# A change to a kernel

A Trainium2 kernel in Tile for eight cores. Each change is traced through the code before it is run; then its result is given, and at the end why.

## The inputs

From the reference program:

~~~python
D_MODEL = 1024
BATCH = 1
SEQ = 512
DEPTH = 2
D_MIX = 1024
MLA_HEADS = 8
QK_NOPE = 64
QK_ROPE = 32
QK_HEAD = QK_NOPE + QK_ROPE
V_HEAD = 64
Q_LORA = 384
KV_LORA = 256
MLA_WIDTH = MLA_HEADS * V_HEAD
ROPE_THETA = 10000.0
Q_BLOCK = 128
POOL_WINDOWS = (2, 4, 8, 16)
POOL_GROUPS = len(POOL_WINDOWS)
POOL_WIDTH = D_MIX - MLA_WIDTH
POOL_GROUP_DIM = POOL_WIDTH // POOL_GROUPS
D_IN = Q_LORA + KV_LORA + QK_ROPE + POOL_WIDTH
D_FF = 2816
EPS = 1e-6
kernel_name = "hybrid_mla_pool_macaron_encoder"
_drawn_inputs = setup_float32
def setup_float32(seed: int = 0) -> dict:
    key = jax.random.key(0)
    ks = jax.random.split(key, 20)
    f32 = jnp.float32
    def w(k, shape, fan_in):
        return jax.random.normal(k, shape, f32) * (fan_in ** -0.5)
    def gain(k, shape):
        return 1.0 + 0.02 * jax.random.normal(k, shape, f32)
    return {
        "x": jax.random.normal(ks[0], (BATCH, SEQ, D_MODEL), f32),
        "ffn1_norm": gain(ks[1], (DEPTH, D_MODEL)),
        "ffn1_w_gu": w(ks[2], (DEPTH, D_MODEL, 2 * D_FF), D_MODEL),
        "ffn1_w_down": w(ks[3], (DEPTH, D_FF, D_MODEL), D_FF),
        "mix_norm": gain(ks[4], (DEPTH, D_MODEL)),
        "w_in": w(ks[5], (DEPTH, D_MODEL, D_IN), D_MODEL),
        "q_lat_norm": gain(ks[6], (DEPTH, Q_LORA)),
        "kv_lat_norm": gain(ks[7], (DEPTH, KV_LORA)),
        "w_uq": w(ks[8], (DEPTH, Q_LORA, MLA_HEADS * QK_HEAD), Q_LORA),
        "w_uk": w(ks[9], (DEPTH, KV_LORA, MLA_HEADS * QK_NOPE), KV_LORA),
        "w_uv": w(ks[10], (DEPTH, KV_LORA, MLA_HEADS * V_HEAD), KV_LORA),
        "q_norm": gain(ks[11], (DEPTH, QK_HEAD)),
        "k_norm": gain(ks[12], (DEPTH, QK_HEAD)),
        "w_pool": w(ks[13], (DEPTH, POOL_GROUPS, POOL_GROUP_DIM, POOL_GROUP_DIM), POOL_GROUP_DIM),
        "pool_scale": gain(ks[14], (DEPTH, POOL_WIDTH)),
        "w_out": w(ks[15], (DEPTH, D_MIX, D_MODEL), D_MIX),
        "ffn2_norm": gain(ks[16], (DEPTH, D_MODEL)),
        "ffn2_w_gu": w(ks[17], (DEPTH, D_MODEL, 2 * D_FF), D_MODEL),
        "ffn2_w_down": w(ks[18], (DEPTH, D_FF, D_MODEL), D_FF),
    }
def setup_float32(seed=0):
    import zlib
    import numpy as np
    out = dict(_drawn_inputs(seed))
    spreads = {}
    factors = {'ffn1_norm': 4.879,
     'mix_norm': 3.926,
     'q_lat_norm': 8.0,
     'kv_lat_norm': 8.0,
     'q_norm': 8.0,
     'k_norm': 8.0,
     'pool_scale': 4.023,
     'ffn2_norm': 6.246}
    for name, (base, spread) in spreads.items():
        noise = np.random.default_rng([zlib.crc32(name.encode()), seed]).standard_normal(out[name].shape)
        drawn = base * np.exp(spread * noise) if base else spread * noise
        out[name] = __import__('jax').numpy.asarray(drawn.astype(out[name].dtype))
    for name, factor in factors.items():
        out[name] = (out[name] * factor).astype(out[name].dtype)
    return out
def setup_inputs():
    return {k: jnp.asarray(v).astype(jnp.bfloat16) for k, v in setup_float32(0).items()}
~~~

## The kernel

This version passes the check below. Parts that the changes do not touch are left out, as marked.

~~~python
import numpy as np
import ml_dtypes
import concourse.bass as bass
from concourse import mybir
ALL = ("core_a", "core_b", "hbm")
BF = mybir.dt.bfloat16
F32 = mybir.dt.float32
F16 = mybir.dt.float16
I32 = mybir.dt.int32
ACT = mybir.ActivationFunctionType
ALU = mybir.AluOpType
AX = mybir.AxisListType
GROUPS = [list(range(8))]
EPS = 1e-6
HID = 352
LAT = {"P": 0.2, "V": 0.13, "S": 0.2}
# ... lines 17 to 33 left out
def _band_table():
    out = np.zeros((8, 128, 5, 128), np.float32)
    for core in range(8):
# ... lines 37 to 39 left out
        for i in range(512):
            lo, hi = max(i - left, 0), min(i + right + 1, 512)
            full[lo:hi, i] = 1.0 / (hi - lo)
# ... lines 43 to 46 left out
class Ev:
    def __init__(self):
        self.t = None
class Sched:
    def __init__(self):
        self.free = {"P": 0.0, "V": 0.0, "S": 0.0}
        self.threads = []
        self.n = 0
    def spawn(self, gen, t, prio=0):
        ev = Ev()
        self.n += 1
        self._next({"gen": gen, "prio": prio, "n": self.n, "ev": ev}, t, None)
        return ev
    def _next(self, th, t, eng):
        self.now = t + LAT.get(eng, 0.0)
        try:
            th["req"] = th["gen"].send(eng)
        except StopIteration:
            th["ev"].t = self.now
            return
        if isinstance(th["req"], tuple):
            th["req"], th["sp"] = {th["req"][0]: th["req"][1]}, th["req"][2] if len(th["req"]) > 2 else 0
        else:
            th["sp"] = 0
        same = eng == "P" and isinstance(th["req"], dict) and "P" in th["req"]
        th["t"] = t if same else self.now
        self.threads.append(th)
    def run(self):
        while self.threads:
            best = None
            for th in self.threads:
                r = th["req"]
                if isinstance(r, Ev):
                    if r.t is None:
                        continue
                    key = (max(th["t"], r.t), -1, 0, th["n"])
                    eng = None
                elif isinstance(r, float):
                    key, eng = (th["t"] + r, -1, 0, th["n"]), None
                else:
                    eng = min(r, key=lambda e: max(th["t"], self.free[e]) + r[e])
                    key = (max(th["t"], self.free[eng]), th["sp"], th["prio"], th["n"])
                if best is None or key < best[0]:
                    best = (key, th, eng)
            key, th, eng = best
            self.threads.remove(th)
            if eng is None:
                self._next(th, key[0], None)
            else:
                end = key[0] + th["req"][eng]
                self.free[eng] = end
                self._next(th, end, eng)
def kernel(tc, ins, outs):
    nc = tc.nc
    v, s, pe, sp = nc.vector, nc.scalar, nc.tensor, nc.sync
    out = outs[0]
    ident_d = nc.inline_tensor(np.eye(128).astype(ml_dtypes.bfloat16), name="ident_tab")
    rope_d = nc.inline_tensor(_rope_table(), name="rope_tab")
    band_d = nc.inline_tensor(_band_table(), name="band_tab")
    sc = Sched()
    with (
        tc.sbuf_pool(name="const", bufs=1) as cp,
        tc.sbuf_pool(name="wts", bufs=1) as wp,
        tc.sbuf_pool(name="act", bufs=2) as ap,
        tc.sbuf_pool(name="st", bufs=2) as stp,
        tc.psum_pool(name="ps", bufs=1) as pp,
    ):
        def bank(tag, dtype=F32, shape=None):
# ... lines 115 to 137 stand in the diff
        wdn = [wp.tile([128, 3, 1024], BF, name=f"wdn{i}") for i in range(3)]
        for w in wgu:
            nc.gpsimd.memset(w[:, :, :, HID:384], 0.0)
        def load_gu(f):
            l, key = f // 2, ("ffn1", "ffn2")[f % 2]
            src = ins[key + "_w_gu"][l].rearrange("(c p) n -> p c n", p=128)
            for cc in range(4):
                for h in range(2):
                    sp.dma_start(
                        out=wgu[f % 3][:, cc * 2 : cc * 2 + 2, h, 0:HID],
                        in_=src[:, cc * 2 : cc * 2 + 2, bass.ds(pid * HID + h * 2816, HID)],
                    )
        def load_dn(f):
            l, key = f // 2, ("ffn1", "ffn2")[f % 2]
            dsrc = ins[key + "_w_down"][l]
            for t in range(2):
                sp.dma_start(out=wdn[f % 3][:, t, :], in_=dsrc[t * 128 : t * 128 + 128, :])
            sp.dma_start(out=wdn[f % 3][0:96, 2, :], in_=dsrc[256:352, :])
        rope = cp.tile([128, 4, 64], F32, name="rope")
        band = cp.tile([128, 5, 128], BF, name="band")
        mixw = [{}, {}]
        def load_mix(l):
            m = mixw[l]
            m["uqb"] = wp.tile([128, 3, 96], BF, name=f"wuqb{l}")
            sp.dma_start(out=m["uqb"][:], in_=ins["w_uq"][l].rearrange("(t p) n -> p t n", p=128))
            m["ukvb"] = wp.tile([128, 2, 128], BF, name=f"wukvb{l}")
            sp.dma_start(out=m["ukvb"][:, :, 0:64], in_=ins["w_uk"][l].rearrange("(t p) n -> p t n", p=128))
            sp.dma_start(out=m["ukvb"][:, :, 64:128], in_=ins["w_uv"][l].rearrange("(t p) n -> p t n", p=128))
            m["latg"] = wp.tile([128, 5], BF, name=f"latg{l}")
            sp.dma_start(out=m["latg"][:, 0:3], in_=ins["q_lat_norm"][l].rearrange("(t p) -> p t", p=128))
            sp.dma_start(out=m["latg"][:, 3:5], in_=ins["kv_lat_norm"][l].rearrange("(t p) -> p t", p=128))
            m["qkb"] = wp.tile([128, 2, 96], BF, name=f"qkgb{l}")
            sp.dma_start(out=m["qkb"][:, 0, :], in_=ins["q_norm"][l].partition_broadcast(128))
            sp.dma_start(out=m["qkb"][:, 1, :], in_=ins["k_norm"][l].partition_broadcast(128))
            m["pool"] = wp.tile([128, 64], BF, name=f"wpool{l}")
            sp.dma_start(out=m["pool"][:], in_=ins["w_pool"][l, 0])
            m["psb"] = wp.tile([128, 1], BF, name=f"psb{l}")
            sp.dma_start(out=m["psb"][64:128, :], in_=ins["pool_scale"][l].unsqueeze(1))
            m["out"] = wp.tile([128, 1024], BF, name=f"wout{l}")
            sp.dma_start(out=m["out"][0:64, :], in_=ins["w_out"][l, bass.ds(pid * 64, 64), :])
# ... lines 178 to 191 stand in the diff
        load_mix(0)
        load_gu(1)
        load_dn(1)
        load_gu(2)
        load_dn(2)
        load_mix(1)
        def prep_mix(l):
            m = mixw[l]
            E = lambda dv, ds: {"V": dv, "S": ds}
            def ev(e, dst, src, scale=None):
                if e == "S":
                    s.activation(dst, src, ACT.Copy, scale=1.0 if scale is None else scale)
                elif scale is None:
                    v.tensor_copy(dst, src)
                else:
                    v.tensor_scalar(dst, src, scale, None, ALU.mult)
            lg = wp.tile([128, 5], F32, name=f"latgf{l}")
            ev((yield E(0.07, 0.2)), lg[:], m["latg"][:])
            m["uq"] = wp.tile([128, 3, 128], F16, name=f"wuq{l}")
            m["ukv"] = wp.tile([128, 2, 128], F16, name=f"wukv{l}")
            for t in range(3):
                ev((yield E(0.15, 0.2)), m["uq"][:, t, 0:96], m["uqb"][:, t, :], lg[:, t : t + 1])
            for t in range(2):
                ev((yield E(0.15, 0.2)), m["ukv"][:, t, :], m["ukvb"][:, t, :], lg[:, 3 + t : 4 + t])
            ev((yield E(0.1, 0.2)), m["uq"][:, :, 96:112], m["uq"][:, :, 80:96])
            ev((yield E(0.1, 0.2)), m["uq"][:, :, 112:128], m["uq"][:, :, 64:80])
            m["ps"] = wp.tile([128, 1], F32, name=f"pscale{l}")
            ev((yield E(0.07, 0.2)), m["ps"][64:128, :], m["psb"][64:128, :])
            g = wp.tile([128, 2, 96], F32, name=f"qkg{l}")
            ev((yield E(0.15, 0.2)), g[:, 0, :], m["qkb"][:, 0, :], 1.0 / 16)
            ev((yield E(0.15, 0.2)), g[:, 1, :], m["qkb"][:, 1, :], float(np.sqrt(96.0)))
            tab = wp.tile([128, 4, 256], F32, name=f"qktab{l}")
            for i, o_pe, o_n in ((0, 64, 0), (1, 128, 192)):
                bc = lambda a, b: g[:, i, a:b].unsqueeze(1).to_broadcast([128, 4, b - a])
                yield ("V", 0.35)
                v.tensor_copy(tab[:, :, o_n : o_n + 64], bc(0, 64))
                yield ("V", 0.25)
                v.tensor_tensor(tab[:, :, o_pe : o_pe + 32], rope[:, :, 0:32], bc(64, 96), ALU.mult)
                yield ("V", 0.15)
                v.tensor_tensor(tab[:, :, o_pe + 32 : o_pe + 48], rope[:, :, 32:48], bc(80, 96), ALU.mult)
                yield ("V", 0.15)
                v.tensor_tensor(tab[:, :, o_pe + 48 : o_pe + 64], rope[:, :, 48:64], bc(64, 80), ALU.mult)
            m["tab"] = tab
        def rsqrt(val, n, o):
            y = stp.tile([128, n], I32, tag=f"rs0_{n}", bufs=4, name="rs0")
            yield ("V", 0.08)
            v.tensor_scalar(y[:], val.bitcast(I32), -0.5, float(0x5F1FFFF9), ALU.mult, ALU.add)
            y = y[:].bitcast(F32)
            for it, (k0, k1) in enumerate(((-0.703952253, 0.703952253 * 2.38924456), (-0.5, 1.5))):
                a = stp.tile([128, n], F32, tag=f"rsa_{n}", bufs=4, name="rsa")
                b = stp.tile([128, n], F32, tag=f"rsb_{n}", bufs=4, name="rsb")
                y1 = stp.tile([128, n], F32, tag=f"rsy_{n}_{it}", bufs=4, name="rsy")
                yield ("V", 0.08)
                v.tensor_tensor(a[:], y, y, ALU.mult)
                yield ("V", 0.08)
                v.scalar_tensor_tensor(b[:], a[:], k0, val, ALU.mult, ALU.mult)
                yield ("V", 0.08)
                v.scalar_tensor_tensor(y1[:], b[:], k1, y, ALU.add, ALU.mult)
                y = y1[:]
            o[0] = y
        def broadcast(dst, src, stream, **pat):
            with tc.collective(replica_groups=GROUPS, shared_outs=[dst], sems=1, stream=stream) as cc:
                (sem,) = cc.sems
                inc = cc.remote_dma_broadcast_einops(dst, src, remote_sem=sem, **pat)
                cc.wait_inc(sem, inc, acquire=[dst])
        def copy(e, dst, src, **kw):
            if e == "S":
                s.activation(dst, src, ACT.Copy, **kw)
            else:
                v.tensor_copy(dst, src)
        xT, xa = {}, {}
        def norm_gather(j, kind, l):
            x = xT[j]
            sq = ap.tile([128, 8, 16], BF, tag=f"sq{j}", bufs=1, name="sq")
            yield ("S", 0.2)
            s.activation(sq[:], x[:], ACT.Square)
            xg = ap.tile([128, 8, 16], F32, tag=f"xg{j}", bufs=1, name="xg")
            g = gains[:, kind, l, :].unsqueeze(2).to_broadcast([128, 8, 16])
            def gained():
                yield gready
                yield ("V", 0.2)
                v.tensor_tensor(xg[:], x[:], g, ALU.mult)
            sc.spawn(gained(), sc.now - 0.15, -1)
            ps = bank(f"a{j}", F32, [128, 16])
            yield ("P", 0.25, -2)
            for c in range(8):
                pe.matmul(ps[:], lhsT=ones[:], rhs=sq[:, c, :], start=(c == 0), stop=(c == 7))
            val = stp.tile([128, 16], F32, tag="val", bufs=4, name="val")
            yield ("V", 0.08)
            v.tensor_scalar(val[:], ps[:], 1.0 / 1024, EPS, ALU.mult, ALU.add)
            o = [None]
            yield from rsqrt(val[:], 16, o)
            xn = ap.tile([128, 8, 16], F16, tag=f"xn{j}", bufs=2, name="xn")
            yield ("V", 0.2)
# ... lines 286 to 294 stand in the diff
                e = yield (eng or {"S": 0.48, "V": 0.6})
                src = ps[:].rearrange("p c (S r) -> p S c r", r=16)
                copy(e, part[:, :, hf * 4 : hf * 4 + 4, :], src)
            for hf in range(2):
                ps = bank(("a", "b")[hf] + str(j), F32, [128, 4, 128])
                yield ("P", dur * 4, pr)
                for c in range(4):
                    mm(ps[:, c, :], hf * 4 + c)
                evs.append(sc.spawn(evac(ps, hf, None), sc.now))
            yield evs[0]
# ... lines 305 to 324 stand in the diff
            w, x = wgu[f % 3], xa[j]
            gp, up = bank(f"a{j}", F32, [128, 3, 128]), bank(f"b{j}", F32, [128, 3, 128])
            th = ap.tile([128, 3, 128], F32, tag="th", bufs=3, name="th")
            sg = ap.tile([128, 3, 128], F32, tag="sg", bufs=3, name="sg")
            h = ap.tile([128, 3, 128], F16, tag=f"h{j}", bufs=1, name="h")
            def silu(t0, t1):
                n = t1 - t0
                yield ("S", 0.05 + 0.105 * n)
                s.activation(th[:, t0:t1], gp[:, t0:t1], ACT.Tanh, scale=0.5)
                yield ("V", 0.06 + 0.135 * n)
                v.scalar_tensor_tensor(sg[:, t0:t1], th[:, t0:t1], 1.0, gp[:, t0:t1], ALU.add, ALU.mult)
                yield ("V", 0.06 + 0.135 * n)
                v.scalar_tensor_tensor(h[:, t0:t1], sg[:, t0:t1], 1.0 / 32, up[:, t0:t1], ALU.mult, ALU.mult)
            evs = []
            for t in range(3):
                for hh, ps in ((0, gp), (1, up)):
                    yield ("P", 0.53, pr)
                    for c in range(8):
# ... lines 343 to 349 stand in the diff
                if t == 1:
                    evs.append(sc.spawn(silu(0, 2), sc.now))
                if t == 2:
                    evs.append(sc.spawn(silu(2, 3), sc.now))
            yield evs[0]
            yield evs[1]
            if j == 1 and f % 2 == 0:
                pgo[f // 2].t = sc.now
            def mm(ps, c):
                for t in range(3):
                    k = 128 if t < 2 else 96
                    pe.matmul(
                        ps,
                        lhsT=wdn[f % 3][0:k, t, c * 128 : c * 128 + 128],
                        rhs=h[0:k, t, :],
# ... lines 365 to 371 stand in the diff
            d = {"front": [Ev() for _ in range(4)], "prow_ev": [Ev() for _ in range(4)]}
            d["prow"] = wp.tile([128, 4, 128], F16, name=f"prow{l}")
            d["qT"] = wp.tile([128, 4, 128], F16, name=f"qT{l}")
            d["kT"] = wp.tile([128, 4, 128], F16, name=f"kT{l}")
            d["vb"] = wp.tile([128, 4, 66], F16, name=f"vb{l}")
            d["qk"] = wp.tile([128, 4, 2, 97], F16, name=f"qk{l}")
            nc.gpsimd.memset(d["kT"][96:97, :, :], -1.0)
            nc.gpsimd.memset(d["vb"][:, :, 64:65], 1.0)
# ... lines 380 to 433 stand in the diff
            tq = ap.tile([128, 256], F32, tag="tq", bufs=4, name="tq")
            def sumsq(col, lo, hi):
                junk = ap.tile([128, 96], BF, tag="junk", bufs=4, name="junk")
                yield ("S", 0.25)
                s.activation(junk[:, 0 : hi - lo], ph[:, lo:hi], ACT.Square, accum_out=ss[:, col : col + 1])
            def gainrope():
                yield ("V", 0.34)
                v.tensor_tensor(tq[:], ph[:, 0:256], m["tab"][:, j, :], ALU.mult)
                pv = tq[:, 64:192].rearrange("p (a b) -> p a b", a=2)
                yield ("V", 0.1)
                v.tensor_tensor(pv[:, :, 0:32], pv[:, :, 0:32], pv[:, :, 32:64], ALU.add)
            t0 = sc.now
            eq = [sc.spawn(sumsq(*a), t0) for a in ((1, 128, 160), (2, 192, 256), (0, 0, 96))]
            val = stp.tile([128, 3], F32, tag="val3", bufs=4, name="val3")
            tt = stp.tile([128, 4], F32, tag="tt", bufs=4, name="tt")
            yield ("V", 0.08)
            v.tensor_tensor(tt[:, 0:2], ph[:, 320:322], epsc[:], ALU.add)
            yield ("V", 0.08)
            v.tensor_copy(val[:, 1:2], tt[:, 1:2])
            eg = sc.spawn(gainrope(), sc.now)
            ep = sc.spawn(prow(), sc.now)
            for e in eq:
                yield e
            yield ("V", 0.08)
            v.scalar_tensor_tensor(tt[:, 2:3], ss[:, 1:2], tt[:, 1:2], ss[:, 2:3], ALU.mult, ALU.add)
            yield ("V", 0.08)
            v.scalar_tensor_tensor(val[:, 0:1], tt[:, 0:1], EPS, ss[:, 0:1], ALU.mult, ALU.add)
            yield ("V", 0.08)
            v.scalar_tensor_tensor(val[:, 2:3], tt[:, 1:2], 96.0 * EPS, tt[:, 2:3], ALU.mult, ALU.add)
            o = [None]
            yield from rsqrt(val[:], 3, o)
            r = o[0]
            qk = d["qk"]
            yield eg
            def kscale():
                yield ("V", 0.08)
                v.scalar_tensor_tensor(tt[:, 3:4], r[:, 2:3], tt[:, 1:2], r[:, 1:2], ALU.mult, ALU.mult)
                yield ("V", 0.08)
                v.tensor_scalar(qk[:, j, 1, 64:96], tq[:, 128:160], tt[:, 3:4], None, ALU.mult)
            ek = sc.spawn(kscale(), sc.now)
            def vscale():
                yield ("S", 0.2)
                s.activation(d["vb"][:, j, 0:64], ph[:, 256:320], ACT.Copy, scale=r[:, 1:2])
            def qscale():
                yield ("V", 0.1)
                v.tensor_scalar(qk[:, j, 0, 0:96], tq[:, 0:96], r[:, 0:1], None, ALU.mult)
            eqs = sc.spawn(qscale(), sc.now)
            yield ("S", 0.2)
            s.activation(qk[:, j, 1, 0:64], tq[:, 192:256], ACT.Copy, scale=r[:, 2:3])
            evv = sc.spawn(vscale(), sc.now)
# ... lines 484 to 486 left out
            pt = bank(f"b{j}", F16, [96, 2, 128])
            yield ("P", 0.14, 1)
            pe.transpose(pt[:, 1, :], qk[:, j, 1, 0:96], id16[:])
            pe.transpose(pt[:, 0, :], qk[:, j, 0, 0:96], id16[:])
            yield ("S", 0.16)
            s.activation(d["kT"][0:96, j, :], pt[:, 1, :], ACT.Copy)
            yield ("V", 0.12)
            v.tensor_copy(d["qT"][0:96, j, :], pt[:, 0, :])
            yield evv
        def attend(l, j):
            m, d = mixw[l], mx[l]
            qk, qT, kT, vb, prow = d["qk"], d["qT"], d["kT"], d["vb"], d["prow"]
            ay = ap.tile([128, 128], F16, tag=f"ay{j}", bufs=1, name="ay")
            def pool():
                pm = bank(f"b{j}", F32, [128, 128])
                terms = [(j, 0 if j == 0 else (2 if j == 3 else 1))]
                if j < 3:
                    terms.append((j + 1, 3))
                if j > 0:
                    terms.append((j - 1, 4))
                yield ("P", 0.2, 3)
                for n, (jj, b) in enumerate(terms):
                    pe.matmul(pm[:], lhsT=prow[:, jj, :], rhs=band[:, b, :], start=(n == 0), stop=(n == len(terms) - 1))
                mxd = ap.tile([128, 128], F16, tag="mxd", bufs=4, name="mxd")
                yield ("S", 0.16)
                s.activation(mxd[:], pm[:], ACT.Copy)
                py = bank(f"b{j}", F32, [128, 128])
                yield ("P", 0.07, 3)
                pe.matmul(py[64:128, :], lhsT=m["pool"][:], rhs=mxd[:], start=True, stop=True)
                yield ("S", 0.25)
                s.activation(ay[64:128, :], py[64:128, :], ACT.Copy, scale=m["ps"][64:128, :])
            pd = sc.spawn(pool(), sc.now, 3)
            ps = bank(f"a{j}", F32, [128, 512])
            yield ("P", 0.27, 2)
            pe.matmul(ps[:], lhsT=qT[0:96, j, :], rhs=kT[0:96, :, :], start=True, stop=True)
            yield ("V", 0.6)
            v.tensor_reduce(qk[:, j, 0, 96:97], ps[:], AX.X, ALU.max)
            pt = bank(f"a{j}", F16, [97, 128])
            yield ("P", 0.07, 1)
            pe.transpose(pt[:], qk[:, j, 0, :], id16[:])
            yield ("V", 0.1)
            v.tensor_copy(qT[96:97, j, :], pt[96:97, :])
            yield pd
            st = bank(f"b{j}", F32, [128, 4, 128])
            yield ("P", 0.27, 1)
            for t in range(4):
                pe.matmul(st[:, t, :], lhsT=kT[0:97, t, :], rhs=qT[0:97, j, :], start=True, stop=True)
            pT = ap.tile([128, 4, 128], F16, tag=f"pT{j}", bufs=1, name="pT")
            yield ("S", 0.48)
            s.activation(pT[:], st[:], ACT.Exp, scale=16.0)
            po = bank(f"a{j}", F32, [128, 65])
            yield ("P", 0.15, 1)
            for t in range(4):
                pe.matmul(po[:], lhsT=pT[:, t, :], rhs=vb[:, t, 0:65], start=(t == 0), stop=(t == 3))
            rc = stp.tile([128, 1], F32, tag="rc", bufs=4, name="rc")
            yield ("V", 0.07)
            v.reciprocal(rc[:], po[:, 64:65])
            av = ap.tile([128, 64], F16, tag="av", bufs=4, name="av")
            yield ("V", 0.12)
            v.tensor_scalar(av[:], po[:, 0:64], rc[:], None, ALU.mult)
            pa = bank(f"a{j}", F16, [64, 128])
            yield ("P", 0.07, 1)
            pe.transpose(pa[:], av[:], id16[:])
            yield ("V", 0.12)
            v.tensor_copy(ay[0:64, :], pa[:])
            def mm(dst, c):
                pe.matmul(dst, lhsT=m["out"][:, c * 128 : c * 128 + 128], rhs=ay[:], start=True, stop=True)
            yield from evac_reduce(j, mm, 0.07, id16, 4)
        gready = Ev()
# ... lines 556 to 561 stand in the diff
            v.memset(epsc[:, 1:2], EPS)
            gps = bank("b0", BF, [128, 48])
            yield ("P", 0.1)
            pe.transpose(gps[:], gsrc[:], ident[0:48, 0:48])
# ... lines 566 to 590 stand in the diff
                yield from front(l, j)
                mx[l]["front"][j].t = sc.now
# ... lines 593 to 599 stand in the diff
            yield ("P", 0.1)
            pe.transpose(pt[:], xo[:].rearrange("p r c -> p (r c)"), ident[:])
            xr = ap.tile([128, 128], BF, tag=f"xr{j}", bufs=1, name="xr")
            yield ("V", 0.12)
            v.tensor_copy(xr[:], pt[:])
            fin = ap.tile([128, 8, 128], BF, tag=f"fin{j}", bufs=1, name="fin")
            broadcast(fin[:], xr[:], f"ag{j}", repeat="R p f -> S p R f")
            sp.dma_start(
                out=out[0, j * 128 : j * 128 + 128, :].rearrange("(R r) (c d) -> (r c) R d", r=16, c=8),
                in_=fin[:],
            )
        def reload():
            for e in mx[0]["front"]:
                yield e
# ... lines 614 to 619 stand in the diff
        ET = mybir.EngineType
# ... lines 621 to 627 stand in the diff
~~~

## The check

Each version is built for the chip and then run in the instruction-level simulator with its race detector on. The run must end, and the outputs must be finite and agree with the reference within bounds. A version can fail by a data race, a semaphore race, a deadlock, NaN or inf, wrong values, a read of memory that it has not written, or a refusal by the build. The simulator fills memory that was never written with NaN and refuses most reads of bytes that still belong to an earlier tile. Tile gives a tile its slot at its first write; tiles of one tag take their slots in the order in which the code first writes them, while other ready work may be reordered; a deadlock over slots is found when the kernel is built. The race detector takes semaphore waits and drains, with what follows from them, as order. Queue order serves between TensorE's matmuls and transposes, except in the row-tile case below; on another engine it does not order a compute instruction's write after an earlier compute instruction's read, whatever the distance. It also counts as data races, when nothing orders them, two engines on one PSUM bank and 32-partition quadrant, reads included; two matmuls from different row tiles of one tiling mode into one bank and quadrant; and two Pool instructions in which different Q7 cores both read or both write the same 16 partitions, the cores being counted from each operand's start partition. A wait on an engine's compute instruction covers its earlier compute instructions. Most reads of SBUF or PSUM bytes last written under another tensor's name are refused, padding included.

## Change 1, to the kernel above

~~~diff
--- before.py
+++ after.py
@@ -115,23 +115,21 @@
             return pp.tile(shape or [128, 512], dtype, tag=tag, bufs=1, name="bk" + tag)
         ident = cp.tile([128, 128], BF, name="ident")
         s.dma_start(out=ident[:], in_=ident_d[:, :])
-        pid = nc.sync.partition_id()
-        x0 = cp.tile([128, 4, 128], BF, name="x0")
-        for j in range(4):
-            sp.dma_start(
-                out=x0[:, j, :],
-                in_=ins["x"][0, bass.ds(pid * 16 + 128 * j, 16), :].rearrange("r (c d) -> (r c) d", c=8),
-            )
+        xrow = [ap.tile([128, 1024], BF, tag=f"fin{j}", bufs=1, name=f"xrow{j}") for j in range(4)]
+        sp.dma_start(out=xrow[0][:], in_=ins["x"][0, 0:128, :])
         gsrc = cp.tile([48, 128], BF, name="gsrc")
         for n, key in enumerate(("ffn1_norm", "mix_norm", "ffn2_norm")):
             s.dma_start(
                 out=gsrc[n * 16 : n * 16 + 16, :], in_=ins[key][:, :].rearrange("l (c d) -> (l c) d", c=8)
             )
+        pid = nc.sync.partition_id()
+        x0 = cp.tile([128, 4, 128], BF, name="x0")
         id16 = cp.tile([128, 128], F16, name="id16")
         id8 = cp.tile([128, 128], F16, name="id8")
-        sel = cp.tile([128, 64], F16, name="sel")
+        sel = cp.tile([128, 2, 64], F16, name="sel")
         ones = cp.tile([128, 128], BF, name="ones")
         lones = cp.tile([128, 2], BF, name="lones")
+        warm = cp.tile([128, 128], BF, name="warm")
         epsc = cp.tile([128, 2], F32, name="epsc")
         gains = cp.tile([128, 3, 2, 8], F32, name="gains")
         wgu = [wp.tile([128, 8, 2, 384], BF, name=f"wgu{i}") for i in range(3)]
@@ -178,14 +176,28 @@
             sp.dma_start(out=m["out"][64:128, :], in_=ins["w_out"][l, bass.ds(pid * 64 + 512, 64), :])
         wlat = wp.tile([128, 8, 768], BF, name="wlat")
         wrow = wp.tile([128, 8, 128], BF, name="wrow")
+        wls = wp.tile([128, 8, 128], BF, name="wls")
+        nc.gpsimd.memset(wls[:, :, 80:96], 0.0)
         def load_in(l):
             wic = ins["w_in"][l].rearrange("(c p) n -> p c n", p=128)
+            wlt = ins["w_in"][l][:, 0:640].rearrange("(c p) (t n) -> p c t n", p=128, n=128)
+            for t in range(5):
+                sp.dma_start(out=wls[:, :, t * 16 : t * 16 + 16], in_=wlt[:, :, t, bass.ds(pid * 16, 16)])
+            sp.dma_start(out=wls[:, :, 96:128], in_=wic[:, :, 640:672])
             for cc in range(4):
                 sp.dma_start(out=wlat[:, cc * 2 : cc * 2 + 2, :], in_=wic[:, cc * 2 : cc * 2 + 2, 0:768])
             sp.dma_start(out=wrow[:], in_=wic[:, :, bass.ds((pid // 2) * 128 + 672, 128)])
-            mixw[l]["lat"], mixw[l]["row"] = wlat, wrow
+            mixw[l].update(lat=wlat, row=wrow, ls=wls)
         load_gu(0)
+        sp.dma_start(out=xrow[1][:], in_=ins["x"][0, 128:256, :])
         load_dn(0)
+        for j in range(2, 4):
+            sp.dma_start(out=xrow[j][:], in_=ins["x"][0, j * 128 : j * 128 + 128, :])
+        for j in range(4):
+            sp.dma_start(
+                out=x0[:, j, :],
+                in_=ins["x"][0, bass.ds(pid * 16 + 128 * j, 16), :].rearrange("r (c d) -> (r c) d", c=8),
+            )
         sp.dma_start(out=rope[:], in_=rope_d[:, :, :])
         sp.dma_start(out=band[:], in_=band_d[bass.ds(pid, 1), :, :, :].rearrange("o p b f -> (o p) b f"))
         load_in(0)
@@ -286,9 +298,53 @@
             v.tensor_tensor(xn[:], xg[:], o[0].unsqueeze(1).to_broadcast([128, 8, 16]), ALU.mult)
             dst = ap.tile([128, 8, 128], F16, tag=f"xa{j}", bufs=2, name="xa")
             broadcast(dst[:], xn[:].rearrange("p c r -> p (c r)"), f"ag{j}", repeat="R p f -> S p R f")
-            xa[j] = dst
+            xa[j] = lambda c: dst[:, :, c * 16 : c * 16 + 16]
             yield 3.5
-        def evac_reduce(j, mm, dur, idm, pr, last=False):
+        def first_norm(j):
+            xr = xrow[j]
+            junk = ap.tile([128, 1024], BF, tag=f"part{j}", bufs=1, name="xjunk")
+            ss = stp.tile([128, 1], F32, tag="xss", bufs=4, name="xss")
+            yield ("S", 1.0)
+            s.activation(junk[:], xr[:], ACT.Square, accum_out=ss[:])
+            val = stp.tile([128, 1], F32, tag="xval", bufs=4, name="xval")
+            yield ("V", 0.08)
+            v.tensor_scalar(val[:], ss[:], 1.0 / 1024, EPS, ALU.mult, ALU.add)
+            o = [None]
+            yield from rsqrt(val[:], 1, o)
+            xs = ap.tile([128, 8, 128], F16, tag=f"recv{j}", bufs=2, name="xs")
+            yield ("V", 0.35)
+            v.tensor_scalar(xs[:].rearrange("p c d -> p (c d)"), xr[:], o[0], None, ALU.mult)
+            pt = bank(f"a{j}", F16, [128, 8, 128])
+            dst = ap.tile([128, 8, 128], F16, tag=f"xa{j}", bufs=2, name="xa")
+            g = gains[:, 0, 0, :]
+            yield gready
+            evs = []
+            def ev_v():
+                yield ("V", 0.62)
+                v.tensor_tensor(
+                    dst[:, 0:4, :], pt[:, 0:4, :], g[:, 0:4].unsqueeze(2).to_broadcast([128, 4, 128]), ALU.mult
+                )
+            def ev_s():
+                for c in range(4, 8):
+                    yield ("S", 0.2)
+                    s.activation(dst[:, c, :], pt[:, c, :], ACT.Copy, scale=g[:, c : c + 1])
+            for hf in range(2):
+                yield ("P", 0.45)
+                for c in range(hf * 4, hf * 4 + 4):
+                    pe.transpose(pt[:, c, :], xs[:, c, :], id16[:])
+                evs.append(sc.spawn((ev_v, ev_s)[hf](), sc.now))
+            for e in evs:
+                yield e
+            xa[j] = lambda c: dst[:, c, :]
+        def load_xT(j):
+            pt = bank(f"b{j}", BF, [128, 128])
+            yield ("P", 0.1)
+            pe.transpose(pt[:], x0[:, j, :], ident[:])
+            t = ap.tile([128, 8, 16], F32, tag=f"xT{j}", bufs=2, name="xT")
+            yield ("V", 0.2)
+            v.tensor_copy(t[:], pt[:].rearrange("p (r c) -> p c r", c=8))
+            xT[j] = t
+        def evac_reduce(j, mm, dur, idm, pr, last=False, on_pe=True):
             part = ap.tile([128, 8, 8, 16], F16, tag=f"part{j}", bufs=1, name="part")
             evs = []
             def evac(ps, hf, eng):
@@ -305,20 +361,29 @@
             yield evs[1]
             recv = ap.tile([128, 8, 128], F16, tag=f"recv{j}", bufs=2, name="recv")
             broadcast(recv[:], part[:].rearrange("p S c r -> p S (c r)"), f"aa{j}", rearrange="R p S f -> S p R f")
-            yield 2.6
-            red = bank(f"a{j}", F32, [128, 128])
-            yield ("P", 0.53, -1)
-            for r in range(8):
-                pe.matmul(red[:], lhsT=idm[:], rhs=recv[:, r, :], start=(r == 0), stop=(r == 7))
+            arrive = sc.now + 2.6
+            if j not in xT:
+                yield from load_xT(j)
+            yield float(max(0.0, arrive - sc.now))
+            if on_pe:
+                red = bank(f"a{j}", F32, [128, 128])
+                yield ("P", 0.53, -1)
+                for r in range(8):
+                    pe.matmul(red[:], lhsT=idm[:], rhs=recv[:, r, :], start=(r == 0), stop=(r == 7))
+            else:
+                red = ap.tile([128, 128], F32, tag=f"red{j}", bufs=1, name="red")
+                yield ("V", 1.14)
+                v.tensor_reduce(red[:], recv[:].rearrange("p R f -> p f R"), AX.X, ALU.add)
+            k = 8.0 if idm is id8 and not on_pe else 1.0
             yield ("V", 0.2)
             rv = red[:].rearrange("p (c r) -> p c r", c=8)
             if last:
                 xo = ap.tile([128, 16, 8], BF, tag=f"xo{j}", bufs=1, name="xo")
-                v.tensor_tensor(xo[:].rearrange("p r c -> p c r"), rv, xT[j][:], ALU.add)
+                v.scalar_tensor_tensor(xo[:].rearrange("p r c -> p c r"), rv, k, xT[j][:], ALU.mult, ALU.add)
                 xT[j] = xo
                 return
             xn = ap.tile([128, 8, 16], F32, tag=f"xT{j}", bufs=2, name="xT")
-            v.tensor_tensor(xn[:], rv, xT[j][:], ALU.add)
+            v.scalar_tensor_tensor(xn[:], rv, k, xT[j][:], ALU.mult, ALU.add)
             xT[j] = xn
         def ffn(f, j, last=False):
             pr = 10 + 10 * f
@@ -343,7 +408,7 @@
                         pe.matmul(
                             ps[:, t, :],
                             lhsT=w[:, c, hh, t * 128 : t * 128 + 128],
-                            rhs=x[:, :, c * 16 : c * 16 + 16],
+                            rhs=x(c),
                             start=(c == 0),
                             stop=(c == 7),
                         )
@@ -365,7 +430,7 @@
                         start=(t == 0),
                         stop=(t == 2),
                     )
-            yield from evac_reduce(j, mm, 0.2, id8, pr - 5, last)
+            yield from evac_reduce(j, mm, 0.2, id8, pr - 5, last, on_pe=(f != 1 and j > 1))
         pgo = [Ev(), Ev()]
         mx = []
         for l in range(2):
@@ -380,54 +445,83 @@
             mx.append(d)
         def front(l, j):
             m, d, x = mixw[l], mx[l], xa[j]
-            zl = bank(f"a{j}", F32, [128, 4, 128])
-            zb = bank(f"b{j}", F32, [128, 3, 128])
-            la = ap.tile([128, 8, 128], F16, tag=f"la{j}", bufs=1, name="la")
             lsq = ap.tile([128, 5, 128], BF, tag=f"lsq{j}", bufs=1, name="lsq")
+            evs = []
             def z(ps, w):
                 for c in range(8):
-                    pe.matmul(ps, lhsT=w[:, c, :], rhs=x[:, :, c * 16 : c * 16 + 16], start=(c == 0), stop=(c == 7))
-            evs = []
-            def evac(src, lo, hi, nsq):
-                n = hi - lo
-                e = yield {"S": 0.05 + 0.107 * n, "V": 0.06 + 0.135 * n}
-                copy(e, la[:, lo:hi, :], src)
-                if nsq:
-                    yield ("V", 0.06 + 0.067 * nsq)
-                    v.tensor_tensor(lsq[:, lo : lo + nsq], la[:, lo : lo + nsq], la[:, lo : lo + nsq], ALU.mult)
+                    pe.matmul(ps, lhsT=w[:, c, :], rhs=x(c), start=(c == 0), stop=(c == 7))
             pr = 18 + 20 * l
-            for t in range(4):
+            if j < 3:
+                zb = bank(f"b{j}", F32, [128, 2, 128])
+                yield ("P", 0.53, pr - 3)
+                z(zb[:, 0, :], m["ls"])
+                lb = ap.tile([128, 2, 128], F16, tag=f"lb{j}", bufs=1, name="lb")
+                e = yield {"S": 0.16, "V": 0.2}
+                copy(e, lb[:, 0, :], zb[:, 0, :])
+                lt = ap.tile([128, 5, 128], F16, tag=f"la{j}", bufs=1, name="la")
+                broadcast(
+                    lt[:], lb[0:80, 0, :], f"la{j}", repeat="R (t j) f -> S (R j) t f", sizes={"t": 5}
+                )
+                arrive = sc.now + 3.2
                 yield ("P", 0.53, pr)
-                z(zl[:, t, :], m["lat"][:, :, t * 128 : t * 128 + 128])
-                if t == 1:
-                    evs.append(sc.spawn(evac(zl[:, 0:2], 0, 2, 2), sc.now))
-            evs.append(sc.spawn(evac(zl[:, 2:4], 2, 4, 2), sc.now))
-            for t in range(2):
-                yield ("P", 0.53, pr)
-                z(zb[:, t, :], m["lat"][:, :, 512 + t * 128 : 640 + t * 128])
-            yield ("P", 0.53, pr)
-            z(zb[:, 2, :], m["row"][:])
-            evs.append(sc.spawn(evac(zb[:], 4, 7, 1), sc.now))
-            yield evs[0]
-            yield evs[1]
+                z(zb[:, 1, :], m["row"])
+                e = yield {"S": 0.16, "V": 0.2}
+                copy(e, lb[:, 1, :], zb[:, 1, :])
+                la, kpe, ksel, zt = lt, lb[:, 0, :], sel[:, 1, :], lb[:, 1, :]
+                if arrive > sc.now:
+                    yield float(arrive - sc.now)
+                def squares():
+                    yield ("V", 0.4)
+                    v.tensor_tensor(lsq[:], la[:], la[:], ALU.mult)
+                evs = [sc.spawn(squares(), sc.now)] * 3
+            else:
+                zl = bank(f"a{j}", F32, [128, 4, 128])
+                zb = bank(f"b{j}", F32, [128, 3, 128])
+                la = ap.tile([128, 8, 128], F16, tag=f"la{j}", bufs=1, name="la")
+                def evac(src, lo, hi, nsq):
+                    n = hi - lo
+                    e = yield {"S": 0.05 + 0.107 * n, "V": 0.06 + 0.135 * n}
+                    copy(e, la[:, lo:hi, :], src)
+                    if nsq:
+                        yield ("V", 0.06 + 0.067 * nsq)
+                        v.tensor_tensor(lsq[:, lo : lo + nsq], la[:, lo : lo + nsq], la[:, lo : lo + nsq], ALU.mult)
+                for t in range(4):
+                    yield ("P", 0.53, pr)
+                    z(zl[:, t, :], m["lat"][:, :, t * 128 : t * 128 + 128])
+                    if t == 1:
+                        evs.append(sc.spawn(evac(zl[:, 0:2], 0, 2, 2), sc.now))
+                evs.append(sc.spawn(evac(zl[:, 2:4], 2, 4, 2), sc.now))
+                for t in range(2):
+                    yield ("P", 0.53, pr)
+                    z(zb[:, t, :], m["lat"][:, :, 512 + t * 128 : 640 + t * 128])
+                evs.append(sc.spawn(evac(zb[:, 0:2], 4, 6, 1), sc.now))
+                kpe, ksel, zt = la[:, 5, :], sel[:, 0, :], la[:, 6, :]
+                yield evs[0]
+                yield evs[1]
             ph = bank(f"a{j}", F32, [128, 322])
-            zr = None
             yield ("P", 0.07 * 3, 1)
             for t in range(3):
                 pe.matmul(ph[:, 0:128], lhsT=la[:, t, :], rhs=m["uq"][:, t, :], start=(t == 0), stop=(t == 2))
+            if j < 3:
+                yield evs[0]
             for t in range(3):
                 pe.matmul(ph[:, 320:321], lhsT=lsq[:, t, :], rhs=lones[:, 0:1], start=(t == 0), stop=(t == 2))
             yield evs[2]
             yield ("P", 0.07 * 4, 1)
             for t in range(2):
                 pe.matmul(ph[:, 192:320], lhsT=la[:, 3 + t, :], rhs=m["ukv"][:, t, :], start=(t == 0), stop=(t == 1))
-            pe.matmul(ph[:, 128:192], lhsT=la[0:32, 5, :], rhs=sel[0:32, :], start=True, stop=True)
+            pe.matmul(ph[:, 128:192], lhsT=kpe, rhs=ksel, start=True, stop=True)
             for t in range(2):
                 pe.matmul(ph[:, 321:322], lhsT=lsq[:, 3 + t, :], rhs=lones[:, 1:2], start=(t == 0), stop=(t == 1))
             def prow():
+                if j == 3:
+                    yield ("P", 0.53, 1)
+                    z(zb[:, 2, :], m["row"])
+                    yield ("S", 0.16)
+                    s.activation(zt, zb[:, 2, :], ACT.Copy)
                 zr = bank(f"b{j}", F32, [128, 128])
                 yield ("P", 0.07, 1)
-                pe.matmul(zr[:], lhsT=la[:, 6, :], rhs=id16[:], start=True, stop=True)
+                pe.matmul(zr[:], lhsT=zt, rhs=id16[:], start=True, stop=True)
                 yield ("S", 0.16)
                 s.activation(d["prow"][:, j, :], zr[:], ACT.Copy)
             ss = stp.tile([128, 4], F32, tag="ss", bufs=4, name="ss")
@@ -556,6 +650,7 @@
         def consts():
             yield ("V", 0.1)
             v.memset(ones[:], 1.0)
+            v.memset(warm[:], 1.0)
             v.memset(lones[:, 0:1], 0.25)
             v.memset(lones[:, 1:2], 1.0 / 256)
             v.memset(epsc[:, 0:1], 96.0 * EPS)
@@ -566,25 +661,22 @@
             yield ("V", 0.1)
             v.tensor_copy(gains[:].rearrange("p a b c -> p (a b c)"), gps[:])
             gready.t = sc.now
-            yield 3.0
             yield ("V", 0.2)
             v.tensor_copy(id16[:], ident[:])
             yield ("V", 0.2)
             v.tensor_scalar(id8[:], ident[:], 8.0, None, ALU.mult)
-            yield ("V", 0.2)
-            v.tensor_copy(sel[:, 0:32], ident[:, 0:32])
-            v.tensor_copy(sel[:, 32:48], ident[:, 16:32])
-            v.tensor_copy(sel[:, 48:64], ident[:, 0:16])
+            for i in range(2):
+                yield ("V", 0.2)
+                for o, a, n in ((0, 0, 32), (32, 16, 16), (48, 0, 16)):
+                    v.tensor_copy(sel[:, i, o : o + n], ident[:, i * 96 + a : i * 96 + a + n])
         def chunk(j):
-            pt = bank(f"a{j}", BF, [128, 128])
-            yield ("P", 0.1)
-            pe.transpose(pt[:], x0[:, j, :], ident[:])
-            t = ap.tile([128, 8, 16], F32, tag=f"xT{j}", bufs=2, name="xT")
-            yield ("V", 0.2)
-            v.tensor_copy(t[:], pt[:].rearrange("p (r c) -> p c r", c=8))
-            xT[j] = t
             for l in range(2):
-                yield from norm_gather(j, 0, l)
+                if l == 0:
+                    yield from first_norm(j)
+                    yield ffn0[j]
+                else:
+                    yield from norm_gather(j, 0, l)
+                stage[(2 * l, j)].t = sc.now
                 yield from ffn(2 * l, j)
                 yield from norm_gather(j, 1, l)
                 yield prepped[l]
@@ -593,7 +685,9 @@
                 for e in mx[l]["front"]:
                     yield e
                 yield from attend(l, j)
+                stage[("x", l, j)].t = sc.now
                 yield from norm_gather(j, 2, l)
+                stage[(2 * l + 1, j)].t = sc.now
                 yield from ffn(2 * l + 1, j, l == 1)
             xo = xT[j]
             pt = bank(f"a{j}", BF, [128, 128])
@@ -614,6 +708,21 @@
             load_in(1)
             load_gu(3)
             load_dn(3)
+        stage = {}
+        for f in range(4):
+            for j in range(4):
+                stage[(f, j)] = Ev()
+        for l in range(2):
+            for j in range(4):
+                stage[("x", l, j)] = Ev()
+        def keep_warm(begin, end):
+            if begin is not None:
+                yield begin
+            ps = bank("b0", F32, [128, 128])
+            while end.t is None:
+                yield ("P", 0.1, 99)
+                if end.t is None:
+                    pe.matmul(ps[:], lhsT=warm[:], rhs=warm[:], start=True, stop=True)
         def late(gen, t):
             yield t
             yield from gen
@@ -621,7 +730,11 @@
         with tc.manual_schedule(engines={ET.PE, ET.Activation, ET.DVE}):
             sc.spawn(consts(), 0.0, 0)
             prepped = [sc.spawn(late(prep_mix(l), pgo[l]), 0.0, 9) for l in range(2)]
+            ffn0 = [Ev() for _ in range(4)]
+            ffn0[0].t = ffn0[1].t = ffn0[2].t = ffn0[3].t = 0.0
             for j in range(4):
-                sc.spawn(chunk(j), 0.3 + 0.4 * j, j)
+                sc.spawn(chunk(j), (0.3, 3.0, 6.5, 8.0)[j], j)
+            for l in range(2):
+                sc.spawn(keep_warm(stage[("x", l, 0)], stage[(2 * l + 1, 0)]), 0.0, 99)
             sc.spawn(reload(), 0.0, 9)
             sc.run()
~~~

### Trace

1. Hunks in order.
- Loads: `xrow[j]` (tag `fin{j}`, bufs 1), `x0` later, `sel` becomes [128,2,64], new `warm`.
- Mix weights: `wls` [128,8,128], Pool memset of columns 80:96, two more kinds of DMA in `load_in`.
- Norm: `xa[j]` becomes a callable; new `first_norm` and `load_xT`.
- `evac_reduce`: DVE reduction into `red{j}` in SBUF, factor `k`.
- `front`: for j<3, a sharded latent with a broadcast on stream `la{j}`, tags `lb{j}` and `la{j}`; for j=3, the row product moves into `prow`.
- `consts`: `warm`, `sel`, no 3.0 delay. `chunk`: stages. `keep_warm`: bank `b0`.

2. Are `xrow` and `fin` legal sharers? Both are 2048 bytes per partition. `xrow[j]` is DMA-written and last read by `v.tensor_scalar(xs...)`; `fin` is first written at the end of the chunk. Junk shares `part{j}` (1024×2 bytes), and `xs` shares `recv{j}` with bufs=2. Every earlier tile has its last reader emitted before the next first write, so no slot cycle arises.

3. Is `id16` written before `first_norm` transposes with it? The generator waits only for `gready`, and `consts` writes `id16` after setting it. Running the scheduler: consts takes V 0 to 0.1, P from about 0.23 to 0.33, V from 0.53 to 0.63, so `gready` is about 0.76 and the `id16` copy is emitted there. Chunk 0 starts at 0.3, spends 1.0 on S, then eight small V operations with 0.13 latency each, then 0.35. Its transposes come after 3. The copy is well ahead in program order. `ones`, `epsc`, `lones` and `warm` are set in the first V slot.

4. Layout of the first norm. `xs[:, c, :]` is [token, feature c*128+d]; its transpose gives [d, token] in natural order. The gathered form is `dst[:, :, c*16:c*16+16]`, token R*16+r, which is the same order. `pt` is F16 [128,8,128], 2048 bytes, one bank, and its dtype matches the input. DVE and ACT both read halves of that bank while PE may write the other half; Tile's bank tracking orders same-bank pairs inside one tensor. The gain `g[:, c:c+1]` is F32 [128,1], a legal scale. Each lambda closes over its own generator's `dst`.

5. `load_xT` uses `b{j}` after `yield evs[0]`, `yield evs[1]`, so the previous `b{j}` tile has been read. It transposes BF into BF, and `(r c)` columns are reordered to c r as before. It runs before `norm_gather` needs `xT[j]`.

6. DVE reduction. `on_pe=(f != 1 and j > 1)`: chunks 0 and 1 always use DVE in ffn, chunks 2 and 3 do for f=1. `recv` viewed `p f R` and reduced over X gives the F32 sum over R. `id8` formerly multiplied by 8; now `k` is 8.0 exactly when PE is skipped, and 1.0 otherwise. Attention keeps `on_pe=True` with `id16`, k=1. `(rv*k)+xT` reads at most one PSUM tensor. The values agree.

7. Sharded latent. Core R loads columns t*128+R*16+i into `wls` column t*16+i, so zb row t*16+i holds that latent. The pattern `R (t j) f -> S (R j) t f` puts it at partition R*16+j, tile t: latent t*128+p, exactly what `m["uq"][:, t, :]` expects. Eight ranks times 16 partitions times five tiles cover all of `lt`. The Trainium skill warns that an SBUF DMA side may not step partitions in later dims; how the einops builder splits `(t j)` is not in the printed lines, so that stays a residual risk.

8. Rope key selection. Rows 96:128 hold columns 640:672. `sel[:,1,:]` is copied from `ident[:, 96+a...]`, largest end 96+16+16=128. Rows 0:95 of it are zero, and `lb` rows 80:96 are finite because `wls[:, :, 80:96]` is memset to zero and never overwritten by `load_in(1)`. For j=3 `sel[:,0,:]` has zeros on rows 32:127 against finite columns of `wlat`. No NaN can enter through 0×garbage.

9. PSUM order in `front`. For j<3, zb[:,0] is copied before `z(zb[:,1])` is emitted; start=True clears bits, not data. `lb[:,1]` is written while the broadcast reads `lb[:,0]`: disjoint bytes. The ph groups are each completed before the next begins; the added `yield evs[0]` lies between groups, and `squares` is emitted before lsq is read. For j=3, zb[:,2] is written inside `prow` and read by the ACT copy before `zr` takes `b3`. Does `pt` on `b{j}` follow `prow`? The join is in lines 484 to 486, left out. The same join would keep the j=3 read of `m["row"]` ahead of `reload`.

10. `keep_warm` writes `b0` from `stage[("x",0,0)]` to `stage[(1,0)]`. In that span chunk 0 runs `norm_gather`, which uses `a0`; its attention banks were evacuated before. The check `if end.t is None` follows the grant, so no warm matmul is emitted after ffn begins, and ffn's `up` takes `b0` afterwards. The loop ends because chunk 0's requests carry better sp than 99 and the 3.5 delay elapses. Both operands are `warm`, which is written. The same holds for l=1.

11. Shared tags: `xss`, `xval` and `rs*_1` have bufs=4 for four users. `th` and `sg` have bufs=3 with new timing. A chunk holds `th` from after its fourth PE group until shortly after its sixth. Four overlapping holders would need several nested preemptions, by chunks with a lower `pr` or, at equal `pr`, by lower-numbered ones; chunks enter staggered in ascending order, so this is unlikely.

12. Space, padded to 32 bytes. wts: 36864+18432+12288+2048+2048+19840+10368=101888. const: 5376. act: three chunks at 20736 and one at 20992 give 83200, plus 15616 for shared tags, 98816. st: 3584. Sum 209664, against about 208 KiB; about 3,200 bytes remain.

13. Weighing: no certain fault was met. The riskiest new access is the partition-regrouping broadcast into `lt`; `cc.wait_inc(sem, inc, acquire=[dst])` closes its ordering, and step 7 closes its indexing. The `id16` read is closed by the schedule in step 3. Residual doubts are the builder's treatment of `(t j)`, the `th` slots, and the narrow space margin. The forecast is that the version will pass.

Verdict before the run: it passes the check (chance of passing: 79 in 100).

### Result

The version passed the check.

## Why change 1 passed

A near version deadlocked:

~~~text
concourse.bass_interp.DeadlockException: Deadlock detected!
Tile bkb0_381 (needed by I-387, InstMatmult from kernel.py::342) is waiting for a slot of tag 'b0' of pool 'ps' (bufs=1); all of that tag's slots are held by bkb0_334.
If the tiles on a line above must be live at the same time, raise bufs= for their tag or give some of them another tag.
Core 0, ins I-390, InstMatmult from kernel.py::342 deadlocked waiting for instruction I-387, InstMatmult from kernel.py::342 to start in instruction I-390
Core 0, ins I-396, InstMatmult from kernel.py::342 deadlocked waiting for instruction I-390, InstMatmult from kernel.py::342 to start in instruction I-396
[cut]
~~~

From that version to this one:

~~~diff
--- before.py
+++ after.py
@@ -362,5 +362,8 @@
             recv = ap.tile([128, 8, 128], F16, tag=f"recv{j}", bufs=2, name="recv")
             broadcast(recv[:], part[:].rearrange("p S c r -> p S (c r)"), f"aa{j}", rearrange="R p S f -> S p R f")
-            yield 2.6
+            arrive = sc.now + 2.6
+            if j not in xT:
+                yield from load_xT(j)
+            yield float(max(0.0, arrive - sc.now))
             if on_pe:
                 red = bank(f"a{j}", F32, [128, 128])
@@ -732,5 +735,4 @@
             for j in range(4):
                 sc.spawn(chunk(j), (0.3, 3.0, 6.5, 8.0)[j], j)
-                sc.spawn(late(load_xT(j), 9.0 + 0.1 * j), 0.0, 8)
             for l in range(2):
                 sc.spawn(keep_warm(stage[("x", l, 0)], stage[(2 * l + 1, 0)]), 0.0, 99)
~~~

The fragile place is where `load_xT` takes `bank(f"b{j}", BF, [128, 128])`. That tag has one slot, which chunk j's own products also use. The deciding rule is in the message: a tile waits until the holder of tag 'b0' is released, while queued instructions wait behind it.

The near version ran `late(load_xT(j), 9.0 + 0.1 * j)` as a separate thread, so nothing tied it to chunk 0's use of `b0`. Counting the printed hunks, the message's line is the transpose `pe.transpose(pt[:], x0[:, j, :], ident[:])`. I-387 needs bkb0_381 while bkb0_334 holds the slot. The holder is likely ffn's `up` tile or the second down-projection tile. For the slot to stay held, some remaining access of it must wait on I-387, directly or through other queued work: for instance a TensorE write queued behind it, a read that depends on such a write, or a DVE read queued behind the copy that follows the transpose. The message names neither the holder's role nor those later accesses.

Here the call stands inside `evac_reduce` as `yield from load_xT(j)`, after `yield evs[0]` and `yield evs[1]`. Both evacuation copies are then already emitted, so `b{j}` has no later access. `if j not in xT` makes it run once, and the sum with `xT[j]` comes after it. The later `keep_warm` use of `b0` starts only at `stage[("x", l, 0)]` and stops before ffn.

The trace in hindsight. The forecast was right. Step 5 decided it: it closes the `b{j}` slot with `yield evs[0]`, `yield evs[1]`, the very order the near version lacked, although step 13 ranked the broadcast as riskier. The space sum recounts to 209664 bytes, leaving about 3,200. Step 9 rested on left-out lines 484 to 486, step 7 on how the builder splits `(t j)`, and step 11 on an estimate that four `th` holders are unlikely. The pass settles all three for this build and simulator run; behaviour on a chip was not run.

To carry over. When a helper that takes a single-slot PSUM tag moves into or out of its own scheduled thread, check that every access of the tag's current tile is emitted before the helper's first write.
